# A change to a kernel

A Trainium2 kernel in raw Bass. Each change is traced through the code before it is run; then its result is given, and at the end why.

## The inputs

From the reference program:

~~~python
D_MODEL = 1024
BATCH = 1
SEQ = 1024
DEPTH = 1
MEM_LEN = 256
SB_HEADS = 8
SB_HEAD_DIM = D_MODEL // 16
SB_WIDTH = SB_HEADS * SB_HEAD_DIM
SB_BLOCK = 128
RET_HEADS = 4
RET_QK_DIM = D_MODEL // 8
RET_V_DIM = 2 * RET_QK_DIM
RET_QK_WIDTH = RET_HEADS * RET_QK_DIM
RET_V_WIDTH = RET_HEADS * RET_V_DIM
RET_CHUNK = 128
ROPE_BASE = 10000.0
N_BRANCHES = 2
OFF_SB_Q = 0
OFF_SB_K = OFF_SB_Q + SB_WIDTH
OFF_SB_V = OFF_SB_K + SB_WIDTH
OFF_RET_Q = OFF_SB_V + SB_WIDTH
OFF_RET_K = OFF_RET_Q + RET_QK_WIDTH
OFF_RET_V = OFF_RET_K + RET_QK_WIDTH
OFF_RET_G = OFF_RET_V + RET_V_WIDTH
OFF_GATE = OFF_RET_G + RET_V_WIDTH
IN_WIDTH = OFF_GATE + N_BRANCHES * D_MODEL
MEM_HEADS = 4
MEM_HEAD_DIM = D_MODEL // MEM_HEADS
FFN_HIDDEN = -(-8 * D_MODEL // (3 * 256)) * 256
DN_ALPHA = (2.0 * DEPTH) ** 0.25
DN_BETA = (8.0 * DEPTH) ** -0.25
LN_EPS = 1e-5
kernel_name = "hybrid_stickbreak_retention_deepnorm"
_drawn_inputs = setup_inputs
def setup_inputs(seed: int = 0) -> dict:
    key = jax.random.key(seed)
    ks = jax.random.split(key, 24)
    nrm = lambda k, shape: jax.random.normal(k, shape, jnp.float32)
    def dense(k, fan_in, fan_out, scale=1.0):
        return nrm(k, (DEPTH, fan_in, fan_out)) * (fan_in ** -0.5) * scale
    gain = lambda k: 1.0 + 0.02 * nrm(k, (DEPTH, D_MODEL))
    bias = lambda k, n: 0.02 * nrm(k, (DEPTH, n))
    col_scale = jnp.concatenate([
        jnp.ones((OFF_SB_V,), jnp.float32),
        jnp.full((SB_WIDTH,), DN_BETA, jnp.float32),
        jnp.ones((2 * RET_QK_WIDTH,), jnp.float32),
        jnp.full((RET_V_WIDTH,), DN_BETA, jnp.float32),
        jnp.ones((RET_V_WIDTH + N_BRANCHES * D_MODEL,), jnp.float32)])
    mem_kv_scale = jnp.concatenate([jnp.ones((D_MODEL,), jnp.float32),
                                    jnp.full((D_MODEL,), DN_BETA, jnp.float32)])
    return {
        "x": nrm(ks[0], (BATCH, SEQ, D_MODEL)),
        "mem": nrm(ks[1], (BATCH, MEM_LEN, D_MODEL)),
        "w_in": dense(ks[2], D_MODEL, IN_WIDTH) * col_scale,
        "b_gate": bias(ks[3], N_BRANCHES * D_MODEL),
        "w_sb_o": dense(ks[4], SB_WIDTH, D_MODEL),
        "w_ret_o": dense(ks[5], RET_V_WIDTH, D_MODEL),
        "w_mix_o": dense(ks[6], D_MODEL, D_MODEL, DN_BETA),
        "ln1_g": gain(ks[7]),
        "ln1_b": bias(ks[8], D_MODEL),
        "w_mem_q": dense(ks[9], D_MODEL, D_MODEL),
        "w_mem_kv": dense(ks[10], D_MODEL, 2 * D_MODEL) * mem_kv_scale,
        "w_mem_o": dense(ks[11], D_MODEL, D_MODEL, DN_BETA),
        "ln2_g": gain(ks[12]),
        "ln2_b": bias(ks[13], D_MODEL),
        "w_ffn_in": dense(ks[14], D_MODEL, 2 * FFN_HIDDEN, DN_BETA),
        "w_ffn_out": dense(ks[15], FFN_HIDDEN, D_MODEL, DN_BETA),
        "ln3_g": gain(ks[16]),
        "ln3_b": bias(ks[17], D_MODEL),
    }
def setup_inputs(seed=0):
    import zlib
    import numpy as np
    out = dict(_drawn_inputs(seed))
    spreads = {}
    factors = {'b_gate': 38.346,
     'ln1_g': 7.769,
     'ln1_b': 8.092,
     'ln2_g': 7.929,
     'ln2_b': 7.542,
     'ln3_g': 8.162,
     'ln3_b': 8.212}
    for name, (base, spread) in spreads.items():
        noise = np.random.default_rng([zlib.crc32(name.encode()), seed]).standard_normal(out[name].shape)
        drawn = base * np.exp(spread * noise) if base else spread * noise
        out[name] = __import__('jax').numpy.asarray(drawn.astype(out[name].dtype))
    for name, factor in factors.items():
        out[name] = (out[name] * factor).astype(out[name].dtype)
    return out
~~~

## The kernel

This version passes the check below. Parts that the changes do not touch are left out, as marked.

~~~python
from contextlib import ExitStack
import numpy as np
import concourse.bass as bass
from concourse import mybir
ALU = mybir.AluOpType
ACT = mybir.ActivationFunctionType
F32 = mybir.dt.float32
F32R = mybir.dt.float32r
AX_X = mybir.AxisListType.X
P = 128
D = 1024
SEQ = 1024
HALF = 512
# ... lines 14 to 59 left out
def f32(ap):
    return ap.bitcast(F32)
def half(hf):
    return slice(hf * HALF, (hf + 1) * HALF)
def layer_program(nc, xT, memT, stream8, params, rope, consts, ret_branch, mid_x, hidden_store, outT):
    ctx = ExitStack()
    with ctx:
        def sem(name):
            return ctx.enter_context(nc.semaphore(name))
        def sb(stack, name, shape, dt=F32):
            return stack.enter_context(nc.sbuf_tensor(name, shape, dt))
# ... lines 71 to 91 left out
            y_total, y_total_sq, y_mean2, y_rstd = (
                sb(st, n, [P, HALF]) for n in ("y_total", "y_total_sq", "y_mean2", "y_rstd"))
        acc = sb(ctx, "acc", [P, KT, SEQ])
        w_raw = sb(ctx, "w_raw", [P, 2, D])
        w_hi = [sb(ctx, f"w_hi{s}", [P, D], F32R) for s in range(2)]
        w_lo = [sb(ctx, f"w_lo{s}", [P, D], F32R) for s in range(2)]
        par = sb(ctx, "par", [P, 64])
        one = sb(ctx, "one", [P, 1])
        root_table = sb(ctx, "root_table", [P, 3])
        ident = sb(ctx, "ident", [P, P])
        causal = sb(ctx, "causal", [P, P])
        neg = sb(ctx, "neg", [P, P])
        ln_ones = sb(ctx, "ln_ones", [P, P], F32R)
        with ExitStack() as st:
            rq_hi, rq_lo = sb(st, "rq_hi", [P, SEQ], F32R), sb(st, "rq_lo", [P, SEQ], F32R)
            rk_hi, rk_lo = sb(st, "rk_hi", [P, SEQ], F32R), sb(st, "rk_lo", [P, SEQ], F32R)
            rv_hi, rv_lo = sb(st, "rv_hi", [P, QT, RET_V], F32R), sb(st, "rv_lo", [P, QT, RET_V], F32R)
            tmp_a, tmp_b = sb(st, "tmp_a", [P, SEQ]), sb(st, "tmp_b", [P, SEQ])
            with ExitStack() as s2:
                kt_hi, kt_lo = sb(s2, "kt_hi", [P, 4, P], F32R), sb(s2, "kt_lo", [P, 4, P], F32R)
                state_hi, state_lo = sb(s2, "state_hi", [P, RET_V], F32R), sb(s2, "state_lo", [P, RET_V], F32R)
            rope_sb = sb(st, "rope_sb", [P, 2, SEQ])
            rp_hi, rp_lo = sb(st, "rp_hi", [P, 2, HALF], F32R), sb(st, "rp_lo", [P, 2, HALF], F32R)
            ret_out = sb(st, "ret_out", [P, 2, HALF])
            rt_sum, rt_sq = sb(st, "rt_sum", [P, HALF]), sb(st, "rt_sq", [P, HALF])
            rt_sum_hi, rt_sum_lo, rt_sq_hi, rt_sq_lo = (
                sb(st, n, [P, HALF], F32R) for n in ("rt_sum_hi", "rt_sum_lo", "rt_sq_hi", "rt_sq_lo"))
            r_mean2, r_rstd = sb(st, "r_mean2", [P, HALF]), sb(st, "r_rstd", [P, HALF])
            silu_g = sb(st, "silu_g", [P, 2, SEQ])
            diag = sb(st, "diag", [P, P])
            ret_ones = sb(st, "ret_ones", [P, P], F32R)
        with ExitStack() as st:
            ret_hi, ret_lo = sb(st, "ret_hi", [P, KT, SEQ], F32R), sb(st, "ret_lo", [P, KT, SEQ], F32R)
            gate_ret = sb(st, "gate_ret", [P, 2, SEQ])
        with ExitStack() as st:
            sb_out = sb(st, "sb_out", [P, 4, SEQ])
            with ExitStack() as s2:
                stick_set(s2, 0)
                stick = sb(s2, "stick", [P, 2, SEQ + 1])
                wT_hi, wT_lo = sb(s2, "wT_hi", [P, 2, SEQ], F32R), sb(s2, "wT_lo", [P, 2, SEQ], F32R)
                vT = sb(s2, "vT", [P, SEQ])
            for pieces in (sq_hi, sq_lo, sk_hi, sk_lo, sv_hi, sv_lo, beta):
                pieces.reverse()
            gate_sb = sb(st, "gate_sb", [P, EARLY, SEQ])
            with ExitStack() as s2:
                sb(s2, "gap1", [P, SEQ])
                sbo_hi, sbo_lo = sb(s2, "sbo_hi", [P, 4, SEQ], F32R), sb(s2, "sbo_lo", [P, 4, SEQ], F32R)
                gate_late = sb(s2, "gate_late", [P, KT - EARLY, SEQ])
        with ExitStack() as st:
            a_hi, a_lo = [], []
            for hf in range(2):
# ... lines 143 to 149 stand in the diff
        with ExitStack() as st:
            t_hi, t_lo = {}, {}
            for j in (2, 3):
                t_hi[j], t_lo[j] = (sb(st, f"t{j}_{n}", [P, QUART, HALF], F32R) for n in ("hi", "lo"))
            with ExitStack() as s2:
                sums_c = sb(s2, "sums_c", [P, HALF])
            with ExitStack() as s2:
                sb(s2, "gap2", [P, HALF])
                early_hi, early_lo = sb(s2, "early_hi", [P, 4, HALF], F32R), sb(s2, "early_lo", [P, 4, HALF], F32R)
            h_raw = sb(st, "h_raw", [P, TURNS, HALF])
            with ExitStack() as s2:
                y_sq, y_t = sb(s2, "y_sq", [P, 4, HALF]), sb(s2, "y_t", [P, 2, HALF])
            h_hi, h_lo = sb(st, "h_hi", [P, TURNS, HALF], F32R), sb(st, "h_lo", [P, TURNS, HALF], F32R)
            w_next = sb(st, "w_next", [P, 2, D])
            sums_a = sb(st, "sums_a", [P, 3, HALF])
            with ExitStack() as s2:
                b12_hi, b12_lo = sb(s2, "b12_hi", [P, QUART, HALF], F32R), sb(s2, "b12_lo", [P, QUART, HALF], F32R)
            t_hi[4] = sb(st, "t4_hi", [P, QUART, HALF], F32R)
            t_lo[4] = sb(st, "t4_lo", [P, QUART, HALF], F32R)
            sums_b = sb(st, "sums_b", [P, 2, HALF])
        with ExitStack() as st:
            w_turns = sb(st, "w_turns", [P, 2, 2, D], F32R)
            far2_hi, far2_lo = sb(st, "far2_hi", [P, 4, HALF], F32R), sb(st, "far2_lo", [P, 4, HALF], F32R)
            sb(st, "gap3", [P, 13, HALF])
            far3_hi, far3_lo = sb(st, "far3_hi", [P, 2, HALF], F32R), sb(st, "far3_lo", [P, 2, HALF], F32R)
            w_sixth = sb(st, "w_sixth", [P, 2, D], F32R)
            y_total_hi, y_total_lo, y_total_sq_hi, y_total_sq_lo = (
                sb(st, n, [P, HALF], F32R) for n in ("y_total_hi", "y_total_lo", "y_total_sq_hi", "y_total_sq_lo"))
        with ExitStack() as st:
            ln_t = sb(st, "ln_t", [P, 4, HALF])
            mem_raw = sb(st, "mem_raw", [P, KT, MEM])
            mem_hi, mem_lo = sb(st, "mem_hi", [P, KT, MEM], F32R), sb(st, "mem_lo", [P, KT, MEM], F32R)
            mk_hi, mk_lo = sb(st, "mk_hi", [P, 2, MEM], F32R), sb(st, "mk_lo", [P, 2, MEM], F32R)
            mv_T = sb(st, "mv_T", [P, 2, MEM])
            mv_hi, mv_lo = sb(st, "mv_hi", [P, 2, MEM_DIM], F32R), sb(st, "mv_lo", [P, 2, MEM_DIM], F32R)
            with ExitStack() as s2:
                mq_hi, mq_lo = sb(s2, "mq_hi", [P, 2, SEQ], F32R), sb(s2, "mq_lo", [P, 2, SEQ], F32R)
                prob = [sb(s2, f"prob{hf}", [P, 4, MEM]) for hf in range(2)]
                pT_hi = [sb(s2, f"pT_hi{hf}", [P, 2, HALF], F32R) for hf in range(2)]
                pT_lo = [sb(s2, f"pT_lo{hf}", [P, 2, HALF], F32R) for hf in range(2)]
                neg_max, row_sum, inv_sum = ([sb(s2, f"{n}{hf}", [P, 4]) for hf in range(2)]
# ... lines 191 to 196 stand in the diff
        consts_loaded, consts_ready = sem("consts_loaded"), sem("consts_ready")
        x_loaded = [sem(f"x_loaded{k}") for k in range(KT)]
        x_hi_done, x_split = sem("x_hi_done"), sem("x_split")
        unit_ready = sem("unit_ready")
        unit_drained = [sem(f"unit_drained{s}") for s in range(2)]
        rope_loaded, rope_products, rotated, rot_hi, rot_split = (
            sem(n) for n in ("rope_loaded", "rope_products", "rotated", "rot_hi", "rot_split"))
        rv_hi_done = sem("rv_hi_done")
        rz_ready, rp_hi_done, diag_masked, diag_hi, diag_lo, rp_split = (
            sem(n) for n in ("rz_ready", "rp_hi_done", "diag_masked", "diag_hi", "diag_lo", "rp_split"))
        ret_copied, rt_added, rt_hi, rt_split, norm_ready = (
            sem(n) for n in ("ret_copied", "rt_added", "rt_hi", "rt_split", "norm_ready"))
        r_mean_sq, r_var, r_std, r_rstd_ready, ret_centered, ret_normed, ret_gated = (
            sem(n) for n in ("r_mean_sq", "r_var", "r_std", "r_rstd_ready", "ret_centered", "ret_normed", "ret_gated"))
        ret_hi_done, ret_split = sem("ret_hi_done"), sem("ret_split")
        stick_edge, fill_ready, fill_drained = sem("stick_edge"), sem("fill_ready"), sem("fill_drained")
        qk_hi, fill_hi, v_turned, sv_hi_done, sv_split, z_ready, z_masked, z_read, stick_scanned = (
            sem(n) for n in ("qk_hi", "fill_hi", "v_turned", "sv_hi_done", "sv_split", "z_ready", "z_masked", "z_read",
                             "stick_scanned"))
        acc_saved, acc_back = sem("acc_saved"), sem("acc_back")
        w_ready, wt_ready, wt_hi, wt_split, sbo_ready, sbo_stored = (
            sem(n) for n in ("w_ready", "wt_ready", "wt_hi", "wt_split", "sbo_ready", "sbo_stored"))
        sbo_hi_done, sbo_split, branch_summed = sem("sbo_hi_done"), sem("sbo_split"), sem("branch_summed")
        mem_loaded, mem_hi_done, mem_split = sem("mem_loaded"), sem("mem_hi_done"), sem("mem_split")
        mkq_hi, s_ready, max_ready, neg_ready, exp_done, inv_ready, prob_ready = (
            sem(n) for n in ("mkq_hi", "s_ready", "max_ready", "neg_ready", "exp_done", "inv_ready", "prob_ready"))
        turn_ready, turn_hi, turn_split = sem("turn_ready"), sem("turn_hi"), sem("turn_split")
        t_ready, t_hi_done, t_split_pool, t_split_dve, form_summed = (
            sem(n) for n in ("t_ready", "t_hi_done", "t_split_pool", "t_split_dve", "form_summed"))
        p1_held, u2_held, p5_held, u3_held, c11_done, c22_done, c21_done, c12_done = (
            sem(n) for n in ("p1_held", "u2_held", "p5_held", "u3_held", "c11_done", "c22_done", "c21_done", "c12_done"))
        mid_stored = [sem(f"mid_stored{j}") for j in range(2)]
        gate_ready, hidden_ready = sem("gate_ready"), sem("hidden_ready")
        hidden_stored = [sem(f"hidden_stored{j}") for j in range(2)]
        o_loaded, h_loaded = [sem(f"o_loaded{j}") for j in range(2)], x_loaded[1:1 + TURNS]
        pool_tiles = sem("pool_tiles")
        h_hi_done, h_split, tile_done = (sem(n) for n in ("h_hi_done", "h_split", "tile_done"))
        out_stored = (sem("out_stored"), *x_loaded[1 + TURNS:3 + TURNS])
        y_reloaded = (x_loaded[0], x_loaded[3 + TURNS])
        class Norm:
            def __init__(self, tag):
                (self.summed, self.squared, self.total_added, self.square_added, self.total_ready, self.total_hi,
                 self.total_split, self.sums_taken, self.mean_sq, self.var, self.std, self.inverted, self.centered,
                 self.scaled, self.a_hi, self.a_split, self.affine, self.hi, self.done) = (
                    sem(f"{tag}_{n}") for n in (
                        "summed", "squared", "total_added", "square_added", "total_ready", "total_hi",
                        "total_split", "sums_taken", "mean_sq", "var", "std", "inverted", "centered",
                        "scaled", "a_hi", "a_split", "affine", "hi", "done"))
        n1, n2 = Norm("n1"), Norm("n2")
        def raw(p):
            return w_next if p % 2 else w_raw
        def sum_slot(n):
            return sums_a[:, n % 5, :] if n % 5 < 3 else sums_b[:, n % 5 - 3, :]
        def turn_slot(n, j):
            if j == 3:
                return acc[:, QUART + TURN_ORDER[n], half(0)]
# ... lines 253 to 322 left out
        def _(sp):
# ... lines 324 to 367 left out
            for q in range(2 * KT):
# ... lines 369 to 373 left out
                sp.dma_start(mid_x[k][:, half(hf)], acc[:, k, half(hf)]).then_inc(mid_stored[hf], 16)
# ... lines 375 to 406 left out
        def _(pool):
# ... lines 408 to 435 left out
            def normed_part_lo(q):
# ... lines 437 to 439 left out
                pool.tensor_tensor(lo, acc[:, k, half(hf)], f32(hi), ALU.subtract).then_inc(n2.done, 1)
# ... lines 441 to 446 left out
            def out_lo(m):
                w = out_width(m)
                hi, lo = (part[:, 0:w] for part in out_weight(m))
# ... lines 450 to 515 left out
        def _(pe):
# ... lines 517 to 559 left out
            with pe.Fori(0, RET_HEADS) as h:
# ... lines 561 to 577 left out
                def turn_keys():
                    pe.wait_ge(ret_centered, h * 2)
                    for part, keys in enumerate((rk_hi, rk_lo)):
                        for b in range(4):
                            x = pe.transpose(aux[:, 2 + part, b * P:(b + 1) * P], f32(keys[:, b * P:(b + 1) * P]), ident[:])
# ... lines 583 to 723 left out
                    x.then_inc(sbo_ready, 1)
            def fill(use, ks):
                kind, c, hf = fill_use(use)
                s = c % 2
                for k in ks:
                    wk = slice(k * P, (k + 1) * P)
                    if k == 0:
                        pe.wait_ge(fill_drained, use)
                        if hf == 0:
                            pe.wait_ge(w_split, c + 1)
                    x = pe.matmul(aux[:, 3, :], w_hi[s][:, wk], x_lo[:, k, half(hf)], start=(k == 0), stop=False,
                                  skip_group_check=True)
                    if k == 0 and hf == 0:
                        x.then_inc(chunk_started, 1)
                    pe.matmul(aux[:, 3, :], w_hi[s][:, wk], x_hi[:, k, half(hf)], start=False, stop=False,
                              skip_group_check=True)
                    x = pe.matmul(aux[:, 3, :], w_lo[s][:, wk], x_hi[:, k, half(hf)], start=False, stop=(k == KT - 1),
                                  skip_group_check=True)
                    if k == KT - 1:
                        x.then_inc(fill_ready, 1)
            for g in range(STEPS + 1):
                p, qt = divmod(g, QT)
                if g:
                    turn_w(g - 1, 0)
                if g < STEPS:
                    logits(g)
                    fill(*fill_slot(g, 0))
                if g:
                    turn_w(g - 1, 1)
                    if p and qt == 1:
                        turn_next_v(p)
                        fill(*fill_slot(g, 1))
                        sb_values(g - 1, 0)
                    else:
                        sb_values(g - 1, 0)
                        if g < STEPS:
                            fill(*fill_slot(g, 1))
                    sb_values(g - 1, 1)
                else:
                    fill(*fill_slot(g, 1))
            pe.wait_ge(z_read, 2 * STEPS)
            for k in range(4):
                u = free_unit(U_GSB, 0, 0, k)
                project(CH_GSB + k, (CH_GSB + k) % 2, halves(u), x_hi, x_lo).then_inc(unit_ready, 1)
            for hf in range(2):
                u = free_unit(U_GSB, 0, 0, 4 + hf)
                project(CH_GSB + 4, CH_GSB % 2, [(u[:, half(hf)], half(hf))], x_hi, x_lo, begins=hf == 0
                        ).then_inc(unit_ready, 1)
            for n in range(KT):
                u = free_unit(U_GSB, 0, 0, 6 + n)
                c = CH_GSB + 5 + n // 2
                project(c, c % 2, halves(u), sbo_hi, sbo_lo, kts=4, w0=4 * (n % 2),
                        arrived=(sbo_hi_done, sbo_split)).then_inc(unit_ready, 1)
            def sums(m, hf):
                for part in range(2):
                    if part:
                        pe.wait_ge(m.total_split, hf + 1)
                    for b, t in enumerate(((total_hi, total_lo)[part], (total_sq_hi, total_sq_lo)[part])):
                        if not part:
                            pe.wait_ge(m.total_hi, 2 * hf + b + 1)
                        x = pe.matmul(aux[:, 2 * b + hf, :], ln_ones[:], t[:], start=part == 0, stop=part == 1,
                                      skip_group_check=True)
                x.then_inc(m.sums_taken, 1)
            def residual(m, chunk, first):
                def tiles(q, ks, **how):
                    hf = q // KT
                    return project(chunk + q, q % 2, [(residual_bank(q), slice(0, HALF))], a_hi[hf], a_lo[hf], ks=ks,
                                   arrived=None if q % KT > 1 else (m.a_hi, m.a_split), before=hf * KT, **how)
                for q in range(2):
                    pe.wait_ge(unit_drained[q], first // 2)
                    tiles(q, range(KT - 2), begins=q == 0)
                for q in range(2):
                    tiles(q, range(KT - 2, KT), begins=q == 1).then_inc(unit_ready, 1)
                for q in range(2, 2 * KT):
                    pe.wait_ge(unit_drained[q % 2], first // 2 + max(0, q // 2 - 1))
                    tiles(q, range(KT)).then_inc(unit_ready, 1)
                    if q == KT:
                        sums(m, 0)
            residual(n1, CH_MIX, U_MIX)
            def mem_chunk(h, c, u, j, begins=True):
                return project(h * 6 + (CH_MEM + c), c % 2, [(u[:, j * HALF:j * HALF + MEM], slice(0, MEM))],
                               mem_hi, mem_lo, begins=begins)
            def mem_queries(h, c, u):
                project(h * 6 + (CH_MEM + c), c % 2, halves(u), x_hi, x_lo).then_inc(unit_ready, 1)
            def first_queries(c, u, hf):
                return project(CH_MEM + 4 + c, c, [(u[:, half(hf)], half(hf))], x_hi, x_lo, arrived=(n1.hi, n1.done),
                               before=hf * KT, begins=c == hf)
            def turn_mem_v():
                for dt in range(2):
                    for mt in range(2):
                        t = pe.transpose(aux[:, mt, dt * P:(dt + 1) * P], mv_T[:, dt, mt * P:(mt + 1) * P], ident[:])
                t.then_inc(turn_ready, 1)
            def mem_head(h, more):
                base = U_MEM + 4
                def scores(hf, ends_chunk=False):
                    for dt in range(2):
                        pe.wait_ge(mkq_hi, h * 3 + (2 + dt))
                        for part, (q_part, k_part) in enumerate(((mq_hi, mk_hi), (mq_hi, mk_lo), (mq_lo, mk_hi))):
                            if part == 2:
                                pe.wait_ge(unit_drained[dt], h * 3 + (U_MEM // 2 + 2))
                            for tt in range(4):
                                tok = slice((hf * 4 + tt) * P, (hf * 4 + tt + 1) * P)
                                x = pe.matmul(aux[:, 2 * hf + tt // 2, tt % 2 * MEM:(tt % 2 + 1) * MEM],
                                              q_part[:, dt, tok], k_part[:, dt, :], start=dt == part == 0 and tt % 2 == 0,
                                              stop=dt == 1 and part == 2, skip_group_check=True)
                                if ends_chunk and tt == dt == part == 0:
                                    x.then_inc(chunk_started, 1)
                    x.then_inc(s_ready, 1)
                def turn_p(hf):
                    pe.wait_ge(prob_ready, h * 2 + (hf + 1))
                    for tt in range(4):
# ... lines 835 to 991 left out
            def y_stats(s):
                n = SECTIONS[s][1]
                for part in range(2):
                    if part:
                        pe.wait_ge(n2.total_split, 2 + s + 1)
                    for j, t in enumerate(((y_total_hi, y_total_lo)[part], (y_total_sq_hi, y_total_sq_lo)[part])):
                        if not part:
                            pe.wait_ge(n2.total_hi, 4 + 2 * s + j + 1)
                        x = pe.matmul(stat_bank(s, j), ln_ones[:], t[:, 0:n], start=part == 0, stop=part == 1,
                                      skip_group_check=True)
                x.then_inc(n2.sums_taken, 1)
            def out_product(bank, cols, m, w, r, k):
                hi, lo = (part[:, w] for part in out_weight(m))
                hh, hl = (part[:, cols] for part in h_parts(r))
# ... lines 1006 to 1061 left out
        def _(act):
            for k in range(KT):
                act.dma_start(acc[:, k, :], xT[k * P:(k + 1) * P, :]).then_inc(x_loaded[k], 16)
            for k in range(KT):
                act.wait_ge(x_loaded[k], 16)
                act.activation(x_hi[:, k, :], acc[:, k, :], ACT.Copy).then_inc(x_hi_done, 1)
# ... lines 1068 to 1129 left out
            for k in range(KT):
                act.wait_ge(ret_gated, max(k + 1, 2 * RET_HEADS - 2))
                act.activation(ret_hi[:, k, :], acc[:, k, :], ACT.Copy).then_inc(ret_hi_done, 1)
# ... lines 1133 to 1139 left out
            def save_branch(n):
                act.wait_ge(unit_drained[n == KT - 1], U_GRET // 2 + (KT if n == KT - 1 else n + 2))
                act.dma_start(ret_branch[n], acc[:, n, :]).then_inc(acc_saved, 16)
# ... lines 1143 to 1182 left out
            act.wait_ge(acc_saved, 16 * KT)
            for g in range(STEPS + 1):
                p, qt = divmod(g, QT)
                if g:
                    split_w(g - 1, 0)
                if g < STEPS:
                    read_z(g, 0)
                if g:
                    split_w(g - 1, 1)
                if p and qt == 1:
                    act.wait_ge(v_turned, p)
                    act.activation(sv_hi[p % 2][:], aux[:, 0:2, :].rearrange("p b (t d) -> p (b t) d", d=P), ACT.Copy
                                   ).then_inc(sv_hi_done, 1)
                if g < STEPS:
                    read_z(g, 1)
                    if g in FILL_ENDS:
                        drain_fill(FILL_ENDS[g])
                if g and g % 2 == 0:
                    pair, two = (g - 1) // QT, (g - 1) % QT // 2
                    act.wait_ge(sbo_ready, g // 2)
                    for hd in range(2):
                        act.activation(sb_out[hd * SB_DIM:(hd + 1) * SB_DIM, pair, two * 2 * P:(two + 1) * 2 * P],
                                       aux[0:SB_DIM, 2, hd * 2 * P:(hd + 1) * 2 * P], ACT.Copy).then_inc(sbo_stored, 1)
            act.wait_ge(sbo_stored, 8 * SB_PAIRS)
            for n in range(KT):
                act.dma_start(acc[:, n, :], ret_branch[n]).then_inc(acc_back, 16)
            for k in range(4):
                act.wait_ge(sbo_stored, 8 * SB_PAIRS)
                act.activation(sbo_hi[:, k, :], sb_out[:, k, :], ACT.Copy).then_inc(sbo_hi_done, 1)
            for j in range(4):
                n = EARLY + j
                act.wait_ge(unit_ready, U_GSB + j + 1)
                act.activation(gate_late[:, j, :], unit[:, j % 2, :], ACT.Sigmoid, bias=par[:, 48 + n:49 + n]
                               ).then_inc(unit_drained[j % 2], 1)
            for hf in range(2):
                act.wait_ge(unit_ready, U_GSB + 5 + hf)
                act.activation(gate_late[:, 4, half(hf)], unit[:, hf, half(hf)], ACT.Sigmoid, bias=par[:, 55:56]
                               ).then_inc(unit_drained[hf], 1)
            def split_a(m, hf, k):
                act.activation(a_hi[hf][:, k, :], acc[:, k, half(hf)], ACT.Copy).then_inc(m.a_hi, 1)
            def single_hi(c):
                act.wait_ge(w_loaded[c % 2], (c // 2 + 1) * 16)
                act.wait_ge(chunk_started, c)
                act.activation(w_hi[c % 2][:], w_raw[:, c % 2, :], ACT.Copy).then_inc(w_hi_done, 1)
            def square_of(m, q):
                hf, n = divmod(q, KT)
                act.wait_ge(m.summed, q + 1)
                if q > 1:
                    act.wait_ge(m.square_added, ADDS * hf + (max(1, n - 2) if n > 1 else n - 1))
                act.activation(square[:, n % 2, :], acc[:, n, half(hf)], ACT.Square).then_inc(m.squared, 1)
            def total_hi_parts(m, hf):
# ... lines 1234 to 1242 stand in the diff
                    act.wait_ge(m.inverted, hf)
                act.activation(ln_mean2[:], aux[:, hf, :], ACT.Square).then_inc(m.mean_sq, 1)
            def root(m, hf):
                act.wait_ge(m.var, hf + 1)
                act.activation(ln_mean2[:], ln_rstd[:], ACT.Sqrt).then_inc(m.std, 1)
            def beside_residual(m, which, chunk, last_chunk, tile, others):
                for q in range(1, 2 * KT):
                    if chunk + q + 1 <= last_chunk:
                        single_hi(chunk + q + 1)
                    if q <= KT // 2:
                        split_a(m, 1, 2 * q - 2)
                        split_a(m, 1, 2 * q - 1)
                    if q == KT - 1:
                        act.activation(root_table[:, which:which + 1], one[:], ACT.Sqrt)
                    square_of(m, q - 1)
                    if q == KT:
                        total_hi_parts(m, 0)
                    if q == KT + 1:
                        mean_square(m, 0)
                        root(m, 0)
                    for k in TILES_BESIDE.get(q - 1, ()):
                        tile(k)
                    if q in others:
                        others[q]()
            def normed_tile(q):
                hf, k = divmod(q, KT)
                act.wait_ge(n1.scaled, q + 1)
                act.activation(ln_t[:, q % 4, :], ln_t[:, q % 4, :], ACT.Identity, scale=par[:, k:k + 1],
                               bias=par[:, 8 + k:9 + k]).then_inc(n1.affine, 1)
                act.wait_ge(n1.affine, q + 1)
                act.activation(x_hi[:, k, half(hf)], ln_t[:, q % 4, :], ACT.Copy).then_inc(n1.hi, 1)
            for k in range(KT):
                act.wait_ge(branch_summed, k + 1)
                split_a(n1, 0, k)
            def load_memory():
                act.dma_start(mem_raw[:], memT.rearrange("(a p) t -> p a t", p=P)).then_inc(mem_loaded, 16)
            def split_memory():
                act.wait_ge(mem_loaded, 16)
                for k in range(0, KT, 4):
                    act.activation(mem_hi[:, k:k + 4, :], mem_raw[:, k:k + 4, :], ACT.Copy).then_inc(mem_hi_done, 4)
            beside_residual(n1, 0, CH_MIX, CH_MEM, normed_tile, {KT: load_memory, 2 * KT - 1: split_memory})
            def mem_unit(s):
                return unit[:, s, :].rearrange("p (a t) -> p a t", a=2)[:, :, 0:MEM]
            def keys(h, k):
                act.wait_ge(unit_ready, h * XU + k)
                act.activation(mk_hi[:], mem_unit(0), ACT.Copy, scale=MEM_DIM ** -0.5).then_inc(mkq_hi, 1)
            def mem_values(h, k, s):
                act.wait_ge(unit_ready, h * XU + k)
                act.activation(mv_T[:], mem_unit(s), ACT.Copy).then_inc(unit_drained[s], 1)
            def queries_and_v(h, k):
                act.wait_ge(unit_ready, h * XU + k)
# ... lines 1294 to 1298 left out
            def mem_head(h, more):
# ... lines 1300 to 1310 left out
                def store(hf, k):
                    act.wait_ge(unit_ready, h * XU + (base + k))
                    r = acc[:, bass.ds(h * 2, 2), hf * HALF:(hf + 1) * HALF] if more else \
                        acc[:, 2 * h:2 * h + 2, hf * HALF:(hf + 1) * HALF]
# ... lines 1315 to 1372 left out
            def normed_part(q):
                hf, k = divmod(q, KT)
                act.wait_ge(n2.scaled, q + 1)
                act.activation(acc[:, k, half(hf)], ln_t[:, q % 4, :], ACT.Identity, scale=par[:, 16 + k:17 + k],
                               bias=par[:, 24 + k:25 + k]).then_inc(n2.affine, 1)
                act.wait_ge(n2.affine, q + 1)
                act.activation(normed_x(hf, k)[0], acc[:, k, half(hf)], ACT.Copy).then_inc(n2.hi, 1)
# ... lines 1380 to 1491 left out
            def y_total_hi_parts(s):
                n = SECTIONS[s][1]
                for j, (hi, total_) in enumerate(((y_total_hi, y_total), (y_total_sq_hi, y_total_sq))):
# ... lines 1495 to 1500 left out
                    act.activation(hi[:, 0:n], total_[:, section(s)], ACT.Copy).then_inc(n2.total_hi, 1)
# ... lines 1502 to 1553 left out
        def _(dve):
            dve.memset(f32(ret_ones[:]), 1.0 / RET_V).then_inc(consts_ready, 1)
            dve.memset(f32(ln_ones[:]), 1.0 / D)
            for k in range(KT):
                dve.wait_ge(x_hi_done, k + 1)
                dve.tensor_tensor(x_lo[:, k, :], acc[:, k, :], f32(x_hi[:, k, :]), ALU.subtract).then_inc(x_split, 1)
# ... lines 1560 to 1562 left out
            with dve.Fori(0, RET_HEADS) as h:
                def ready(k):
                    dve.wait_ge(unit_ready, h * RU + (U_RET + k + 1))
                for w in range(2):
# ... lines 1567 to 1578 left out
                    dve.tensor_tensor(tmp_a[:], tmp_a[:], tmp_b[:], ALU.add).then_inc(rotated, 1)
# ... lines 1580 to 1586 left out
                def add_blocks(hf):
                    dve.wait_ge(ret_copied, h * 2 + (hf + 1))
                    dve.wait_ge(rt_split, h * 2 + hf)
                    dve.tensor_tensor(rt_sum[:], head_out(hf)[:, 0, :], head_out(hf)[:, 1, :], ALU.add).then_inc(rt_added, 1)
                    dve.wait_ge(unit_drained[(7 + hf) % 2], h * 5 + (4 + hf))
                    dve.tensor_tensor(rt_sq[:], tmp_b[:, 0:HALF], tmp_b[:, HALF:SEQ], ALU.add).then_inc(rt_added, 1)
# ... lines 1593 to 1602 left out
                def center(hf):
# ... lines 1604 to 1606 left out
                    dve.scalar_tensor_tensor(out=r_rstd[:], in0=aux[:, head_bank(hf, 1), :], scalar=EPS, in1=r_mean2[:],
                                             op0=ALU.add, op1=ALU.subtract).then_inc(r_var, 1)
# ... lines 1609 to 1611 left out
                def scale(hf):
# ... lines 1613 to 1617 left out
                    dve.tensor_tensor(acc[:, bass.ds(h * 2, 2), hf * HALF:(hf + 1) * HALF], head_out(hf),
# ... lines 1619 to 1654 left out
                for e in range(2):
                    r = acc[:, bass.ds(h * 2 + e, 1), :].rearrange("p a t -> p (a t)")
                    dve.tensor_tensor(r, r, silu_g[:, e, :], ALU.mult).then_inc(ret_gated, 1)
            for k in range(KT):
                dve.wait_ge(ret_hi_done, k + 1)
                dve.tensor_tensor(ret_lo[:, k, :], acc[:, k, :], f32(ret_hi[:, k, :]), ALU.subtract).then_inc(ret_split, 1)
            for n in range(KT):
# ... lines 1662 to 1667 left out
                dve.tensor_tensor(acc[:, n, :], unit[:, j, :], gate_ret[:, n % 2, :], ALU.mult).then_inc(unit_drained[j], 1)
# ... lines 1669 to 1678 left out
            def mask_z(g):
                n = (g % QT + 1) * P
                dve.wait_ge(z_ready, 2 * g + 2)
                dve.tensor_tensor(unit[:, :, n - P:n], unit[:, :, n - P:n], neg[:, None, :].to_broadcast([P, 2, P]),
                                  ALU.add).then_inc(z_masked, 2)
# ... lines 1684 to 1710 left out
                if g < STEPS:
                    mask_z(g)
                    scan(g, 0)
                if g:
                    split_w(g - 1, 1)
                if p and qt == 1:
                    dve.wait_ge(sv_hi_done, p + 1)
                    dve.tensor_tensor(sv_lo[p % 2][:], aux[:, 0:2, :].rearrange("p b (t d) -> p (b t) d", d=P),
                                      f32(sv_hi[p % 2][:]), ALU.subtract).then_inc(sv_split, 1)
                if g < STEPS:
                    scan(g, 1)
                    if g in FILL_ENDS:
                        drain_fill(FILL_ENDS[g])
            dve.wait_ge(acc_back, 16 * KT)
            for k in range(4):
                dve.wait_ge(sbo_hi_done, k + 1)
                dve.tensor_tensor(sbo_lo[:, k, :], sb_out[:, k, :], f32(sbo_hi[:, k, :]), ALU.subtract
                                  ).then_inc(sbo_split, 1)
            def add_branch(n):
                j = n % 2
                dve.wait_ge(unit_ready, U_GSB + 6 + n + 1)
                if n < EARLY:
                    dve.wait_ge(fill_drained, FILLS)
                    gate = gate_sb[:, n, :]
                else:
                    dve.wait_ge(unit_drained[0], U_GSB // 2 + 3)
                    dve.wait_ge(unit_drained[1], U_GSB // 2 + 3)
                    gate = gate_late[:, n - EARLY, :]
                dve.tensor_tensor(gate, gate, unit[:, j, :], ALU.mult).then_inc(unit_drained[j], 1)
                dve.wait_ge(unit_drained[j], U_GSB // 2 + 4 + n // 2)
                dve.tensor_tensor(acc[:, n, :], acc[:, n, :], gate, ALU.add).then_inc(branch_summed, 1)
            def split_a(m, hf, k):
                dve.wait_ge(m.a_hi, hf * KT + k + 1)
                dve.tensor_tensor(a_lo[hf][:, k, :], acc[:, k, half(hf)], f32(a_hi[hf][:, k, :]), ALU.subtract
                                  ).then_inc(m.a_split, 1)
            for n in range(KT):
                add_branch(n)
                if n:
                    split_a(n1, 0, n - 1)
            split_a(n1, 0, KT - 1)
            def residual(m, first, q):
                hf, n = divmod(q, KT)
                r = acc[:, n, half(hf)]
                dve.wait_ge(unit_ready, first + q + 1)
                dve.scalar_tensor_tensor(out=r, in0=f32(x_hi[:, n, half(hf)]), scalar=ALPHA, in1=residual_bank(q),
                                         op0=ALU.mult, op1=ALU.add).then_inc(unit_drained[q % 2], 1)
                dve.wait_ge(unit_drained[q % 2], first // 2 + q // 2 + 1)
                dve.scalar_tensor_tensor(out=r, in0=f32(x_lo[:, n, half(hf)]), scalar=ALPHA, in1=r, op0=ALU.mult,
                                         op1=ALU.add).then_inc(m.summed, 1)
                if n == 0:
                    return
# ... lines 1762 to 1779 stand in the diff
                dve.scalar_tensor_tensor(out=ln_rstd[:], in0=aux[:, 2 + hf, :], scalar=EPS, in1=ln_mean2[:],
                                         op0=ALU.add, op1=ALU.subtract).then_inc(m.var, 1)
            def invert(m, hf):
                dve.wait_ge(m.std, hf + 1)
                dve.reciprocal(ln_rstd[:], ln_mean2[:]).then_inc(m.inverted, 1)
            def center(m, q, freed):
                hf, k = divmod(q, KT)
                if q >= 4:
                    dve.wait_ge(freed, q - 3)
                dve.tensor_tensor(ln_t[:, q % 4, :], acc[:, k, half(hf)], aux[:, hf, :], ALU.subtract
                                  ).then_inc(m.centered, 1)
            def scale(m, q):
                dve.wait_ge(m.inverted, q // KT + 1)
                dve.wait_ge(m.centered, q + 1)
                dve.tensor_tensor(ln_t[:, q % 4, :], ln_t[:, q % 4, :], ln_rstd[:], ALU.mult).then_inc(m.scaled, 1)
            def residual_halves(m, first, freed):
                for q in range(2 * KT):
                    residual(m, first, q)
                    if q < KT // 2:
                        split_a(m, 1, 2 * q)
                        split_a(m, 1, 2 * q + 1)
                    if q == KT - 1:
                        total_lo_parts(m, 0)
                    if q == KT:
                        variance(m, 0)
                        invert(m, 0)
                    for k in TILES_BESIDE.get(q, ()):
                        center(m, k, freed)
                    for k in TILES_BESIDE.get(q, ()):
                        scale(m, k)
                    if q == 2 * KT - 2 and m is n1:
                        for k in range(0, KT, 4):
                            dve.wait_ge(mem_hi_done, k + 4)
                            dve.tensor_tensor(mem_lo[:, k:k + 4, :], mem_raw[:, k:k + 4, :], f32(mem_hi[:, k:k + 4, :]),
                                              ALU.subtract).then_inc(mem_split, 4)
                total_lo_parts(m, 1)
            def second_norm(m, freed):
                variance(m, 1)
                for q in range(KT, KT + 2):
                    center(m, q, freed)
                invert(m, 1)
                for q in range(KT, 2 * KT):
                    scale(m, q)
                    if q + 2 < 2 * KT:
                        center(m, q + 2, freed)
            residual_halves(n1, U_MIX, n1.done)
            def keys(h):
                dve.wait_ge(mkq_hi, h * 3 + 1)
                dve.scalar_tensor_tensor(out=mk_lo[:], in0=unit[:, 0, :].rearrange("p (a t) -> p a t", a=2)[:, :, 0:MEM],
                                         scalar=MEM_DIM ** -0.5, in1=f32(mk_hi[:]), op0=ALU.mult, op1=ALU.subtract
                                         ).then_inc(unit_drained[0], 1)
# ... lines 1831 to 1887 left out
            def turn(n):
                k = TURN_ORDER[n]
                dve.wait_ge(n2.affine, KT + QUART + k + 1)
                b11, b21, b12, b22 = (acc[:, k + QUART * row, half(hf)] for hf in range(2) for row in range(2))
# ... lines 1892 to 1913 left out
            def weight_sum(p, j):
# ... lines 1915 to 1927 left out
                out, l, r, op = ((s1, a21, a22, ALU.add), (s2, s1, a11, ALU.subtract),
# ... lines 1929 to 1954 left out
            def sum_c11(p):
# ... lines 1956 to 1958 left out
                dve.tensor_tensor(gated[:, half(0)], held[:, 0, :], product_bank(p, A12), ALU.add).then_inc(c11_done, 1)
            def sum_c22(p):
# ... lines 1961 to 1965 left out
                dve.tensor_tensor(hidden[:, p % 2, half(1)], held[:, 2, :], product_bank(p, S3), ALU.add
# ... lines 1967 to 1972 left out
            def sum_c12(p):
# ... lines 1974 to 1976 left out
                dve.tensor_tensor(gated[:, half(1)], held[:, 1, :], product_bank(p, S4), ALU.add).then_inc(c12_done, 1)
# ... lines 1978 to 2008 left out
            def y_sum(j, o, bank, cols):
# ... lines 2010 to 2012 left out
                dve.scalar_tensor_tensor(out=r, in0=r, scalar=ALPHA, in1=bank[:, 0:cols.stop - cols.start], op0=ALU.mult,
                                         op1=ALU.add).then_inc(n2.summed, 1)
            def y_add(j, o, cols):
# ... lines 2016 to 2020 left out
                dve.tensor_tensor(y_total[:, cols], l, y_acc[:, o, cols], ALU.add
# ... lines 2022 to 2026 left out
                x = dve.tensor_tensor(y_total_sq[:, cols], l, y_sq[:, j % 4, 0:n], ALU.add)
                x.then_inc(n2.square_added, 2 if o == 1 else 1)
            def y_total_lo_parts(s):
                n = SECTIONS[s][1]
                for j, (hi, lo, total_) in enumerate(((y_total_hi, y_total_lo, y_total),
                                                      (y_total_sq_hi, y_total_sq_lo, y_total_sq))):
                    dve.wait_ge(n2.total_hi, 4 + 2 * s + j + 1)
                    x = dve.tensor_tensor(lo[:, 0:n], total_[:, section(s)], f32(hi[:, 0:n]), ALU.subtract)
                x.then_inc(n2.total_split, 1)
            def y_variance(s):
                n = SECTIONS[s][1]
                dve.wait_ge(n2.mean_sq, (3, 4, 6)[s])
                dve.scalar_tensor_tensor(out=y_rstd[:, 0:n], in0=stat_bank(s, 1), scalar=EPS, in1=y_mean2[:, 0:n],
                                         op0=ALU.add, op1=ALU.subtract).then_inc(n2.var, 1)
# ... lines 2041 to 2159 left out
    half = RET_QK // 2
# ... lines 2161 to 2197 left out
~~~

## The check

Each version is built for the chip and then run in the instruction-level simulator with its race detector on. The run must end, and the outputs must be finite and agree with the reference within bounds. A version can fail by a data race, a semaphore race, a deadlock, NaN or inf, wrong values, a read of memory that it has not written, or a refusal by the build. The simulator fills memory that was never written with NaN and refuses most reads of bytes that still belong to an earlier tile.

## Change 1, to the kernel above

~~~diff
--- before.py
+++ after.py
@@ -143,7 +143,7 @@
                 a_hi.append(sb(st, f"a_hi{hf}", [P, KT, HALF], F32R))
                 a_lo.append(sb(st, f"a_lo{hf}", [P, KT, HALF], F32R))
             square = sb(st, "square", [P, 2, HALF])
-            total, total_sq = sb(st, "total", [P, HALF]), sb(st, "total_sq", [P, HALF])
+            sb(st, "gap4", [P, 2, HALF])
             total_hi, total_lo, total_sq_hi, total_sq_lo = (
                 sb(st, n, [P, HALF], F32R) for n in ("total_hi", "total_lo", "total_sq_hi", "total_sq_lo"))
             ln_mean2, ln_rstd = sb(st, "ln_mean2", [P, HALF]), sb(st, "ln_rstd", [P, HALF])
@@ -191,6 +191,7 @@
                                              for n in ("neg_max", "row_sum", "inv_sum"))
         unit = ctx.enter_context(nc.psum_tensor("unit", [P, 2, SEQ], F32))
         aux = ctx.enter_context(nc.psum_tensor("aux", [P, 4, HALF], F32))
+        total, total_sq = aux[:, 1, :], aux[:, 3, :]
         w_loaded = [sem(f"w_loaded{s}") for s in range(2)]
         w_hi_done, w_split, chunk_started = sem("w_hi_done"), sem("w_split"), sem("chunk_started")
         one_ready = sem("one_ready")
@@ -1234,9 +1235,9 @@
                 if hf:
                     act.wait_ge(m.sums_taken, hf)
                 act.wait_ge(m.total_added, ADDS * (hf + 1))
-                act.activation(total_hi[:], total[:], ACT.Copy).then_inc(m.total_hi, 1)
+                act.activation(total_hi[:], total, ACT.Copy).then_inc(m.total_hi, 1)
                 act.wait_ge(m.square_added, ADDS * (hf + 1))
-                act.activation(total_sq_hi[:], total_sq[:], ACT.Copy).then_inc(m.total_hi, 1)
+                act.activation(total_sq_hi[:], total_sq, ACT.Copy).then_inc(m.total_hi, 1)
             def mean_square(m, hf):
                 act.wait_ge(m.sums_taken, hf + 1)
                 if hf:
@@ -1762,18 +1763,18 @@
                 dve.wait_ge(m.summed, q + 1)
                 if n > 1:
                     dve.wait_ge(m.total_added, ADDS * hf + n - 1)
-                dve.tensor_tensor(total[:], acc[:, 0, half(hf)] if n == 1 else total[:], r, ALU.add
+                dve.tensor_tensor(total, acc[:, 0, half(hf)] if n == 1 else total, r, ALU.add
                                   ).then_inc(m.total_added, 1)
                 dve.wait_ge(m.squared, q + 1)
                 if n > 1:
                     dve.wait_ge(m.square_added, ADDS * hf + n - 1)
-                dve.tensor_tensor(total_sq[:], square[:, 0, :] if n == 1 else total_sq[:], square[:, n % 2, :], ALU.add
+                dve.tensor_tensor(total_sq, square[:, 0, :] if n == 1 else total_sq, square[:, n % 2, :], ALU.add
                                   ).then_inc(m.square_added, 1)
             def total_lo_parts(m, hf):
                 dve.wait_ge(m.total_hi, 2 * hf + 1)
-                dve.tensor_tensor(total_lo[:], total[:], f32(total_hi[:]), ALU.subtract)
+                dve.tensor_tensor(total_lo[:], total, f32(total_hi[:]), ALU.subtract)
                 dve.wait_ge(m.total_hi, 2 * hf + 2)
-                dve.tensor_tensor(total_sq_lo[:], total_sq[:], f32(total_sq_hi[:]), ALU.subtract
+                dve.tensor_tensor(total_sq_lo[:], total_sq, f32(total_sq_hi[:]), ALU.subtract
                                   ).then_inc(m.total_split, 1)
             def variance(m, hf):
                 dve.wait_ge(m.mean_sq, hf + 1)
~~~

### Trace

1. The diff, hunk by hunk.
   - Hunk 1: the SBUF tensors `total` and `total_sq` ([P, HALF] each) become an unused `gap4` of [P, 2, HALF].
   - Hunk 2: `total, total_sq = aux[:, 1, :], aux[:, 3, :]`, PSUM views of banks 1 and 3 of `aux`.
   - Hunk 3: ACT's two copies into `total_hi` and `total_sq_hi` read those views.
   - Hunk 4: DVE's running adds read and write those views, and `total_lo_parts` reads them. Semaphores in the path are `total_added`, `square_added`, `total_hi`, `total_split`, `sums_taken`. No wait or increment changes.

2. Space and layout. `gap4` takes 2 x 512 x 4 = 4096 bytes per partition, the same as the two tensors it replaces, so every later tensor in that stack keeps its address. `aux` is [P, 4, HALF] in fp32: each slice `aux[:, b, :]` is 512 x 4 = 2048 bytes, one full bank. `unit` has 2 x 1024 x 4 = 8192 bytes, four banks, so the eight banks are used as before. No growth occurs, and the assignment comes after `aux` is created. `gap4` has no reader among the printed lines.

3. Operand legality. The running add has `total` (PSUM) and `r = acc[:, n, half(hf)]` (SBUF) as inputs and a PSUM output in fp32. The square add has `total_sq` and `square[:, n % 2, :]`. The low part has `total` and `f32(total_hi[:])`. Each has one PSUM tensor input, and the Trainium skill's PSUM page allows VectorE at most one tensor input from PSUM and 4-byte writes. ACT reads PSUM legally. At n = 1 both inputs are SBUF, so nothing unwritten is read: the first write to bank 1 is `acc[:, 0, half(hf)] + r`, and to bank 3 `square[:, 0, :] + square[:, 1, :]`.

4. Are banks 1 and 3 quiet when the first running add comes? At n1, q = 1 is the first add. Bank 3 was used by `fill`, and `add_branch` waits `fill_drained` for FILLS on DVE for the early tiles. Banks 0 and 1 were read as turned values and weights in the stick loop, and the projections into `unit` and the branch sum follow that loop. `add_branch` needs `unit_ready` for projections that consume `sbo_hi`, which are made after all `sbo_stored` counts. The use of those banks before the norm therefore lies upstream of it. The definition of `residual_bank` is left out; the line `pe.wait_ge(unit_drained[q], ...)` ties it to the unit slots. Nothing is concluded from it.

5. First half, hf = 0. DVE adds for q = 1..7, with `total_added` reaching 7 (if ADDS is 7, one per n from 1 to 7, consistent with `ADDS * hf + n - 1`). ACT waits `total_added >= ADDS` and reads bank 1, then increments `total_hi` to 1; after `square_added >= ADDS` it reads bank 3 and increments to 2. DVE at q = KT - 1 calls `total_lo_parts(m, 0)`: it waits `total_hi >= 1`, reads bank 1, waits `total_hi >= 2`, reads bank 3, and increments `total_split`.
   Does PE disturb these? `sums(m, 0)` writes `aux[:, 2 * b + hf, :]`: b = 0 gives bank 0, b = 1 gives bank 2. Neither is bank 1 or bank 3, so the first half's totals stay intact. The banks are disjoint here.

6. Turnover to hf = 1. DVE at q = 9 overwrites bank 1 with the new total. ACT's read of the old one was waited for by DVE in step 5 (`total_hi >= 2`), and DVE's own low-part reads are covered by its wait `dve.wait_ge(m.summed, q + 1)` before the add. Meanwhile `center(m, k, ...)` for the first half reads `aux[:, 0, :]`, and `variance(m, 0)` reads `aux[:, 2, :]`; ACT's `mean_square(m, 0)` reads bank 0. These differ from banks 1 and 3.

7. Second half, hf = 1. After q = 15, `total_added` is 14; ACT copies bank 1 into `total_hi` and sets `total_hi` (the semaphore) to 3, then bank 3 and sets it to 4. DVE after its loop calls `total_lo_parts(m, 1)`:
   `dve.wait_ge(m.total_hi, 2 * hf + 1)` is a wait for 3, then `dve.tensor_tensor(total_lo[:], total, f32(total_hi[:]), ALU.subtract)` reads bank 1.
   PE in `sums(m, 1)`, part 0, b = 0: `pe.wait_ge(m.total_hi, 2 * hf + b + 1)` is also a wait for 3, then `pe.matmul(aux[:, 2 * b + hf, :], ln_ones[:], t[:], start=part == 0, ...)` writes `aux[:, 1, :]`.
   Both engines are released by the same increment. PE writes the bank that DVE is about to read, or is reading.

8. Does anything in `sums` order the write after the read? The DVE increment that follows the reads is `total_split`, given on the second subtraction. PE waits for it with `pe.wait_ge(m.total_split, hf + 1)` only under `if part:`, so part 0 issues both of its matmuls before that wait. In the other direction, DVE's wait before its read is on ACT's `total_hi`, and PE's matmul increments nothing in part 0. Neither order is enforced.
   The b = 1 pair repeats this: PE waits `total_hi >= 4` and writes bank 3, while DVE waits `total_hi >= 4` and reads `total_sq` from bank 3.

9. Could the caller of `sums(m, 1)` wait for `total_split` to reach 2 first? Its call is in left-out lines. That the second half goes through `sums` with hf = 1 follows from `variance`, which reads `aux[:, 2 + hf, :]`, and from `center`, which reads `aux[:, hf, :]`, with `second_norm` using hf = 1. The printed ordering is built so that the high parts go through the array while DVE makes the low parts, and a caller's wait for the split would make the wait in part 1 redundant. Nothing printed supplies such a wait.

10. Consequences at that point. In the passing code the totals lay in SBUF, so the PE write to bank 1 touched nothing DVE read. Now the matmul has `start=True` and overwrites the total with a mean; if PE is first, `total_lo` becomes mean minus `total_hi`, which is wrong by a large amount. If the two overlap, the PSUM page's rule applies: a TensorE write and a VectorE access to one bank and quadrant at once is a collision, and the semaphore guard must be by bank.

11. Remaining places. n2 uses the same `Norm` path in `residual_halves`; `sums` on the second norm has the same wait values, so the hazard would recur. No semaphore count changed, so no wait lost its increment and no cycle is added. NaN is not produced: every read bank was written first.

12. Weighing. The allocation, the operands and the first half close. The second half does not: PE's part-0 matmuls into banks 1 and 3 and DVE's low-part reads of those banks are released by the same `total_hi` counts with no edge between them, on every schedule. Wrong values are possible as a consequence, but the unordered pair is met first, in norm 1. The forecast is a data race on `aux` banks 1 and 3.

Verdict before the run: it fails with a data race (chance of passing: 3 in 100).

### Result

The version failed with a data race.

~~~text
PsumBankConflict: PSUM bank conflict (core 0): PE WRITE(aux) and the earlier DVE READ(aux) both use PSUM bank 5, partitions 0-31, and nothing orders them: the earlier instruction is DVE instruction #589 and engine PE is only synchronized with DVE instructions through #587.
Prior Instruction I-14337 : DVE TensorTensor wait:S[n1_total_hi]>=3 out=[dt.float32r@total_lo_set:[[512, 128], [1, 512]]] in=[dt.float32@aux_set+512:[[2048, 128], [1, 512]], dt.float32@total_hi_set:[[512, 128], [1, 512]]] op=AluOpType.subtract 
Current Instruction I-5960 :  PE Matmult wait:S[n1_total_hi]>=3 out=[dt.float32@aux_set+512:[[2048, 128], [1, 512]]] in=[dt.float32r@total_hi_set:[[512, 128], [1, 512]], dt.float32r@ln_ones_set:[[128, 128], [1, 128]]] start_tensor_calc=True stop_tensor_calc=False tile_size=(128, 128) tile_position=(0, 0) 
~~~

## Trying a fix

Steps 7 and 8 found this: bank 5 is `aux[:, 1, :]`, the PE Matmult is part 0, b = 0 of `sums(m, 1)`, DVE #589 is the `total_lo` subtraction, and both wait `n1_total_hi` >= 3. PE knows DVE only through #587. The `aux[:, 3, :]` pair needs the same order.

~~~diff
--- before.py
+++ after.py
@@ -778,5 +778,5 @@
             def sums(m, hf):
                 for part in range(2):
-                    if part:
+                    if part or hf:
                         pe.wait_ge(m.total_split, hf + 1)
                     for b, t in enumerate(((total_hi, total_lo)[part], (total_sq_hi, total_sq_lo)[part])):
~~~

For hf = 1, PE now waits for `total_split` >= 2 before its first matmul, so both low-part reads precede writes to banks 1 and 3, in both norms. DVE and ACT reach that count without anything from part 0, and PE already waited for it before part 1, so no deadlock should come. Counts and space stay. The main risk is a left-out PE use of bank 1 or 3 while a second-half total is live, above all in n2. Chance of passing: 77 in 100.

The patched version passed the check.

The run confirms that the wait for `total_split` closes the race; the patched version was not run on a chip. It cures the fault and keeps both totals in PSUM. For hf = 1 it gives up the overlap of the part 0 matmuls with DVE's low parts. The first matmul also waits for the read of bank 3 of `aux`, since the first subtraction increments nothing. The forecast's "in both norms" rests on left-out calls.

## Why change 1 failed

The rule comes from the Trainium skill's PSUM page: TensorE and VectorE must not access one bank and quadrant at once, so each bank needs a semaphore guard. Before the change the totals lay in SBUF, where no matmul writes, and a wait for the high parts was enough for part 0.

A run on a chip could be harmed: a collision raises an error and corrupts reads, and a matmul with `start=True` that lands first replaces the total.

The trace in hindsight. The forecast before the first run was right. Steps 7 and 8 decided it, and they hold.

Step 9 rested on the left-out call of `sums` for hf = 1; the message settles that no wait there supplies the order in norm 1. Step 4 left `residual_bank` open; the pass of the patched version shows that no fault of the check remains there. Step 5's value of 7 for ADDS was a supposition.

Step 11 expected the hazard again in the second norm. The repaired `sums` takes `m`, so wherever it serves that norm the wait covers it too; no run shows that fault by itself.

To carry over. When a buffer moves from SBUF into a PSUM bank that a later matmul overwrites, check that the matmul is ordered after the buffer's last reader, by a wait of its own or an earlier one, and not only after the writer of the operand it consumes.
